# Narrower low-part products and later waits in the PE code of the spatial mix, the attention logits and the weighted values

A Trainium2 kernel in raw Bass, reviewed for correctness before it was run.

## The reference

~~~python
import jax, jax.numpy as jnp
from jax import lax
import numpy as np
D_MODEL = 1024
BATCH = 1
SEQ = 1024
DEPTH = 2
N_A_LAYERS = DEPTH // 2
N_B_LAYERS = DEPTH - N_A_LAYERS
CHUNK = 128
SGU_WIDTH = D_MODEL
SGU_GROUPS = 8
SGU_GROUP_DIM = SGU_WIDTH // SGU_GROUPS
HEAD_DIM = 64
N_Q_HEADS = D_MODEL // HEAD_DIM
N_KV_HEADS = 4
Q_PER_KV = N_Q_HEADS // N_KV_HEADS
WINDOW = 128
BLOCK = WINDOW
D_FF = ((8 * D_MODEL // 3 + 255) // 256) * 256
CONV_WIDTH = 3
EPS = 1e-6
kernel_name = "yoco_gmlp_swa_sink_convffn"
def rms_norm(x, g):
    xf = x.astype(jnp.float32)
    y = xf * lax.rsqrt(jnp.mean(xf * xf, axis=-1, keepdims=True) + EPS)
    return (y * g.astype(jnp.float32)).astype(x.dtype)
def alibi_slopes(n_heads):
    h = jnp.arange(1, n_heads + 1, dtype=jnp.float32)
    return jnp.exp2(-8.0 * h / n_heads)
def causal_depthwise_conv(h, w, b):
    c = h.shape[-1]
    y = lax.conv_general_dilated(
        h, w[:, None, :].astype(h.dtype), window_strides=(1,),
        padding=[(CONV_WIDTH - 1, 0)], dimension_numbers=("NWC", "WIO", "NWC"),
        feature_group_count=c)
    return y + b.astype(h.dtype)
def conv_ffn(x, g_norm, w_in, conv_w, conv_b, w_out):
    h = rms_norm(x, g_norm)
    hu = causal_depthwise_conv(h @ w_in, conv_w, conv_b)
    gate, up = jnp.split(hu, 2, axis=-1)
    return (jax.nn.silu(gate) * up) @ w_out
def chunked_sgu(x, g_norm, w_in, g_v, w_s, b_s, w_out):
    b, s, _ = x.shape
    nc = s // CHUNK
    h = rms_norm(x, g_norm)
    z = jax.nn.gelu(h @ w_in, approximate=False)
    u, v = jnp.split(z, 2, axis=-1)
    v = rms_norm(v, g_v).reshape(b, nc, CHUNK, SGU_GROUPS, SGU_GROUP_DIM)
    tril = jnp.tril(jnp.ones((CHUNK, CHUNK), dtype=bool))
    w_causal = jnp.where(tril[None], w_s, 0).astype(v.dtype)
    sv = jnp.einsum("gts,bnsgc->bntgc", w_causal, v) + b_s.T.astype(v.dtype)[None, None, :, :, None]
    y = u.reshape(b, nc, CHUNK, SGU_GROUPS, SGU_GROUP_DIM) * sv
    return y.reshape(b, s, SGU_WIDTH) @ w_out
def to_band(t):
    b, s, hk, hd = t.shape
    blk = t.reshape(b, s // BLOCK, BLOCK, hk, hd)
    prev = jnp.pad(blk[:, :-1], ((0, 0), (1, 0), (0, 0), (0, 0), (0, 0)))
    return jnp.concatenate([prev, blk], axis=2)
def shared_kv(x, g_kv, w_kv, g_k):
    b, s, _ = x.shape
    kv = rms_norm(x, g_kv) @ w_kv
    k, v = jnp.split(kv, 2, axis=-1)
    k = rms_norm(k.reshape(b, s, N_KV_HEADS, HEAD_DIM), g_k)
    v = v.reshape(b, s, N_KV_HEADS, HEAD_DIM)
    return to_band(k), to_band(v)
def swa_sink_attention(x, k_band, v_band, g_norm, w_q, g_q, sinks, w_o):
    b, s, _ = x.shape
    nb = s // BLOCK
    q = (rms_norm(x, g_norm) @ w_q).reshape(b, s, N_Q_HEADS, HEAD_DIM)
    q = rms_norm(q, g_q).reshape(b, nb, BLOCK, N_KV_HEADS, Q_PER_KV, HEAD_DIM)
    logits = jnp.einsum("bntkgd,bnskd->bnkgts", q, k_band).astype(jnp.float32)
    logits = logits * (HEAD_DIM ** -0.5)
    t_idx = jnp.arange(BLOCK)[:, None]
    j_idx = jnp.arange(2 * BLOCK)[None, :]
    dist = t_idx + BLOCK - j_idx
    in_window = (dist >= 0) & (dist < WINDOW)
    first_blk = (jnp.arange(nb) == 0)[:, None, None] & (j_idx < BLOCK)[None]
    mask = in_window[None] & ~first_blk
    slopes = alibi_slopes(N_Q_HEADS).reshape(N_KV_HEADS, Q_PER_KV)
    bias = -slopes[:, :, None, None] * dist.astype(jnp.float32)[None, None]
    logits = jnp.where(mask[None, :, None, None], logits + bias[None, None], -jnp.inf)
    sink = sinks.astype(jnp.float32).reshape(N_KV_HEADS, Q_PER_KV)[None, None, :, :, None, None]
    m = jnp.maximum(jnp.max(logits, axis=-1, keepdims=True), sink)
    p = jnp.exp(logits - m)
    denom = jnp.sum(p, axis=-1, keepdims=True) + jnp.exp(sink - m)
    p = (p / denom).astype(v_band.dtype)
    o = jnp.einsum("bnkgts,bnskd->bntkgd", p, v_band).reshape(b, s, N_Q_HEADS * HEAD_DIM)
    return o @ w_o
def setup_inputs(seed: int = 0) -> dict:
    key = jax.random.key(seed)
    ks = jax.random.split(key, 20)
    def nrm(k, shape, scale):
        return jax.random.normal(k, shape, jnp.float32) * scale
    def gain(k, shape):
        return 1.0 + 0.1 * jax.random.normal(k, shape, jnp.float32)
    qd = N_Q_HEADS * HEAD_DIM
    return {
        "x": nrm(ks[0], (BATCH, SEQ, D_MODEL), 1.0),
        "a_norm": gain(ks[1], (N_A_LAYERS, D_MODEL)),
        "a_w_in": nrm(ks[2], (N_A_LAYERS, D_MODEL, 2 * SGU_WIDTH), D_MODEL ** -0.5),
        "a_v_norm": gain(ks[3], (N_A_LAYERS, SGU_WIDTH)),
        "a_w_s": nrm(ks[4], (N_A_LAYERS, SGU_GROUPS, CHUNK, CHUNK), CHUNK ** -0.5),
        "a_b_s": gain(ks[5], (N_A_LAYERS, SGU_GROUPS, CHUNK)),
        "a_w_out": nrm(ks[6], (N_A_LAYERS, SGU_WIDTH, D_MODEL), SGU_WIDTH ** -0.5),
        "f_norm": gain(ks[7], (DEPTH, D_MODEL)),
        "f_w_in": nrm(ks[8], (DEPTH, D_MODEL, 2 * D_FF), D_MODEL ** -0.5),
        "f_conv_w": nrm(ks[9], (DEPTH, CONV_WIDTH, 2 * D_FF), CONV_WIDTH ** -0.5),
        "f_conv_b": nrm(ks[10], (DEPTH, 2 * D_FF), 0.02),
        "f_w_out": nrm(ks[11], (DEPTH, D_FF, D_MODEL), D_FF ** -0.5),
        "kv_norm": gain(ks[12], (D_MODEL,)),
        "w_kv": nrm(ks[13], (D_MODEL, 2 * N_KV_HEADS * HEAD_DIM), D_MODEL ** -0.5),
        "k_norm": gain(ks[14], (HEAD_DIM,)),
        "b_norm": gain(ks[15], (N_B_LAYERS, D_MODEL)),
        "b_w_q": nrm(ks[16], (N_B_LAYERS, D_MODEL, qd), D_MODEL ** -0.5),
        "b_q_norm": gain(ks[17], (N_B_LAYERS, HEAD_DIM)),
        "b_sinks": nrm(ks[18], (N_B_LAYERS, N_Q_HEADS), 1.0),
        "b_w_o": nrm(ks[19], (N_B_LAYERS, qd, D_MODEL), qd ** -0.5),
    }
def reference(x, a_norm, a_w_in, a_v_norm, a_w_s, a_b_s, a_w_out,
              f_norm, f_w_in, f_conv_w, f_conv_b, f_w_out,
              kv_norm, w_kv, k_norm,
              b_norm, b_w_q, b_q_norm, b_sinks, b_w_o):
    k_band = None
    v_band = None
    for layer in range(DEPTH):
        if layer < N_A_LAYERS:
            i = layer
            x = x + chunked_sgu(x, a_norm[i], a_w_in[i], a_v_norm[i], a_w_s[i], a_b_s[i], a_w_out[i])
        else:
            j = layer - N_A_LAYERS
            x = x + swa_sink_attention(x, k_band, v_band, b_norm[j], b_w_q[j], b_q_norm[j],
                                       b_sinks[j], b_w_o[j])
        x = x + conv_ffn(x, f_norm[layer], f_w_in[layer], f_conv_w[layer], f_conv_b[layer],
                         f_w_out[layer])
        if layer == N_A_LAYERS - 1:
            k_band, v_band = shared_kv(x, kv_norm, w_kv, k_norm)
    return x
_drawn_inputs = setup_inputs
def setup_inputs(seed=0):
    import zlib
    import numpy as np
    out = dict(_drawn_inputs(seed))
    spreads = {}
    factors = {'f_conv_b': 3.245, 'k_norm': 3.597, 'b_norm': 3.514, 'b_q_norm': 3.514, 'b_sinks': 8.0}
    for name, (base, spread) in spreads.items():
        noise = np.random.default_rng([zlib.crc32(name.encode()), seed]).standard_normal(out[name].shape)
        drawn = base * np.exp(spread * noise) if base else spread * noise
        out[name] = __import__('jax').numpy.asarray(drawn.astype(out[name].dtype))
    for name, factor in factors.items():
        out[name] = (out[name] * factor).astype(out[name].dtype)
    return out
~~~

## The kernel before

This version passed the check below.

Parts that the change does not touch are left out, as marked.

~~~python
from contextlib import ExitStack
import concourse.bass as bass
from concourse import mybir
P = 128
D = 1024
T = 1024
KT = D // P
NCH = T // P
HALF = T // 2
HD = 64
NKV = 4
QPK = 4
FF = 2816
FT = FF // P
PAIRS = FT // 2
HB = 1024
RING = 2
EPS = 1e-6
MASKED = 1e30
ALU = mybir.AluOpType
ACT = mybir.ActivationFunctionType
F32 = mybir.dt.float32
F32R = mybir.dt.float32r
AX_X = mybir.AxisListType.X
COL_A_NORM = 0
COL_F_NORM = COL_A_NORM + KT
COL_KV_NORM = COL_F_NORM + 2 * KT
COL_B_NORM = COL_KV_NORM + KT
COL_A_V = COL_B_NORM + KT
COL_QG = COL_A_V + KT
COL_KG = COL_QG + 1
COL_SINK = COL_KG + 1
COL_CONV = COL_SINK + 16
N_PARAM = COL_CONV + 2 * 4 * 2 * FT
R_BANK = ((6, 7), (2, 5), (6, 7), (2, 5))
SPREAD_AT = {0: 0, 1: 2, 3: 4}
LOADS_BEFORE_KV = 4 * KT // 2
ADDED = (0, 14, 30, 44)
OUTS_A = 2 * KT
COLS_A = D // 512
COLS_ALL = (D + 2 * NKV * HD + D) // 512
TILES_A = KT // 2
BANKS_A = OUTS_A // 2
BANKS_B = BANKS_A + NKV * KT
ARENA = 212800
SUB = 4 * P
FIRST = ((0, 0, 1), (0, 1, 2), (0, 2, 4), (1, 0, 2), (1, 2, 4))
FIRST_AT = {0: 1, 1: 2, 4: 3}
RING_F = 7
LEAD = 5
QUADS = 2 * PAIRS
STEPS = 7 * PAIRS
PLAIN_W = 8
PLAIN_P = 16
FW_IN = PLAIN_W + 7 * (QUADS - 2)
FW = FW_IN + STEPS
PROD_IN = PLAIN_P + 7 * (QUADS - 2)
PROD_F = PROD_IN + STEPS
COPIES = 8 + 2 * (QUADS - 2)
ADDS = 5 * (QUADS - 2)
LOADS_F = QUADS // 2
B11, B21, T1, T4, B22, T2, T3, B12 = range(8)
SUMS = ("S1", "S2", "S3", "S4")
RAW = {"A11": 0, "A12": 1, "A22": 3}
PRODUCTS = {"P1": ("A11", B11, 0, True), "P6": ("S2", T2, 1, True), "P2": ("A12", B21, 0, False),
            "P7": ("S3", T3, 1, False), "P5": ("S1", T1, 2, True), "P4": ("A22", T4, 1, False),
            "P3": ("S4", B22, 2, False)}
ORDER = ("P1", "P6", "P2", "P7", "P5", "P4", "P3")
STEADY = [(q, p) for q in range(2) for p in ORDER]
PLAIN_BANK = (((0, 1), (6, 7)), ((3, 4), (2, 1)))
PLAIN_AT = {(0, 0, 0): 1, (0, 1, 0): 2, (1, 0, 0): 3, (1, 1, 0): 4, (0, 0, 1): 5, (0, 1, 1): 6, (1, 0, 1): 7, (1, 1, 1): 8}
TOKENS_BESIDE = ((), (), (0,), (1,), (2,), (3,), (4, 5), (6, 7))
TAIL = 6 * PAIRS
BANKS_U, BANKS_V = (0, 1, 6, 7), (2, 3, 4, 5)
A12, A11, A21, A22 = range(4)
DIRECT = 10
LG_FIRST = 6
V_SLOTS = ((0, 1), (2, 3), (4, 5), (6,), (7,))
OUT_STEPS = ("P2", "P1", "P5", "P6", "P4", "P7", "P3")
OUT_DIRECT = {0: (0, A12), 1: (PAIRS, A11), 4: (2 * PAIRS, A22)}
OUT_SUMMED = {2: 32, 3: 48, 6: 64}
OUT_TARGETS = (((0, 0, 1),), ((0, 0, 1),), ((1, 0, -1), (1, 4, 1)), ((1, 0, 1),), ((0, 4, 1),),
               ((0, 4, -1), (1, 4, -1)), ((1, 0, 1),))
OUT_ADDS = [(s, d, half, first + d, sign) for s in range(7) for d in range(4) for half, first, sign in OUT_TARGETS[s]]
TOKEN_GROUPS = ((0, 4), (4, 8), (8, PAIRS))
PRIOR = (9, 10, 13, 11, 12, 15, 16)
# ... lines 87 to 105 left out
class Count:
    def __init__(self, start=0):
        self.start, self.n, self.i, self.stride, self.first = start, 0, None, 0, 0
    def add(self, k=1):
        self.n += k
        return self.now()
    def now(self, off=0):
        v = self.start + self.n + off
        return v if self.i is None else self.i * self.stride + v
# ... lines 115 to 123 left out
def build(nc, x_t, w_av, w_au, w_ao, w_f_in, w_f_out, w_kv, w_q, w_o, w_s, b_s, params, c_dram, x_dram, out_t):
    ctx = ExitStack()
    with ctx:
        def sem(name):
            return ctx.enter_context(nc.semaphore(name))
        start = (nc.sbuf_base + 31) // 32 * 32
        plan = [0]
        ctx.enter_context(nc.sbuf_tensor("arena", [P, ARENA // 4], F32))
# ... lines 132 to 229 left out
        banks = ctx.enter_context(nc.psum_tensor("banks", [P, 8, HALF], F32))
# ... lines 231 to 365 left out
        def _(sp):
# ... lines 367 to 374 left out
            def x_load(half, *ks):
                tok = slice(half * HALF, (half + 1) * HALF)
                for k in ks:
                    to = gains_landed if half == 0 and k == 0 else x_landed[half][k // 2]
                    sp.dma_start(xT[:, half, k, :], x_t[k * P:(k + 1) * P, tok]).then_inc(to, 16)
            def first_piece(p):
                slot, k0, k1 = FIRST[p]
# ... lines 382 to 431 left out
            def ffn(layer):
                w0, d0 = FW * layer - 6, FT * layer
                w2, p2 = FW * layer + FW_IN, PROD_F * layer + PROD_IN
                def store(i, r):
                    done = i * 2 + (d0 + 2 - r)
                    to = c_dram[bass.ds(i * 2 + (d0 + r), 1), :, :].rearrange("a p t -> (a p) t")
                    sp.wait_ge(c_done, done)
                    sp.dma_start(to, y_row(1, r)).then_inc(c_stored[r], 16)
                c0, f0 = STEPS * layer, 36 * layer
                def direct(m):
# ... lines 442 to 554 left out
        def _(pool):
# ... lines 556 to 593 left out
            def out_sums(layer):
                p2, w2 = PROD_F * layer + PROD_IN, FW * layer + FW_IN
                sums, s3s = 64 * layer, 32 * layer
                def block(g, b):
                    k0, k1 = TOKEN_GROUPS[g]
                    return w_f_out[layer * PAIRS + k0:layer * PAIRS + k1, :, b * SUB:(b + 1) * SUB].rearrange("k p c -> p k c")
                def tiles(to, g):
                    k0, k1 = TOKEN_GROUPS[g]
                    return to[:, k0:k1, :]
# ... lines 603 to 651 left out
            blk, vds = Count(), Count()
            def q_lower(j, n, off):
                pool.wait_ge(q2_hi_done, blk.now(off))
                nc.gpsimd.tensor_tensor(q2[:, :, 1, :],
                                        q_sb[:, bass.ds(j, 1), n, :].rearrange("p a (h d) -> p (a h) d", d=HD),
                                        q2[:, :, 0, :].bitcast(F32), ALU.subtract).then_inc(q2_ready, 1)
            def v_lower(j, part):
                t = slice(4 * part, 4 * part + 4)
                pool.wait_ge(vd_hi_done, vds.add())
                nc.gpsimd.tensor_tensor(vd_lo[:, t, :, :], twice(vv_sb[:, t, bass.ds(j * HD, HD)]),
                                        vd_hi[:, t, :, :].bitcast(F32), ALU.subtract).then_inc(vd_ready, 1)
            def split(slot):
                pool.wait_ge(w_hi_done[slot], use[slot].add())
                nc.gpsimd.tensor_tensor(w_lo[:, slot, :], w_raw[:, slot, :], w_hi[:, slot, :].bitcast(F32),
                                        ALU.subtract).then_inc(w_ready[slot], 1)
            def probabilities(block, n):
# ... lines 668 to 670 left out
                nc.gpsimd.tensor_tensor(p, p, small[:, 4 + n % 2, 16:20].unsqueeze(2)
                                        .broadcast_to([P, QPK, P * (2 - b0)]), ALU.mult).then_inc(p_done, 1)
            def core(j):
                for n in range(NCH):
# ... lines 675 to 700 left out
        def _(act):
# ... lines 702 to 884 left out
            def ffn(layer, norm):
# ... lines 886 to 888 left out
                conv = COL_CONV + layer * 8 * FT
                def upper(i, n, second=False):
                    q, p = STEADY[n % 14]
                    source = PRODUCTS[p][0]
# ... lines 893 to 905 left out
                def copy(i, q, r, product):
                    act.wait_ge(prod_full, product)
                    act.wait_ge(taps_done, i * 4 + (k0 + 2 * q - 2 - r))
                    nc.scalar.activation(z_part(q, r, 0), banks[:, 3 * q, :], ACT.Copy).then_inc(z_copied, 1)
                def tap(i, q, r, plain=False):
                    if plain:
                        act.wait_ge(z_copied, COPIES * layer + PLAIN_AT[q, r, 1])
# ... lines 913 to 924 left out
                def silu(i, r):
                    act.wait_ge(taps_done, i * 4 + (k0 + 2 - r))
                    nc.scalar.activation(y_row(0, r), y_row(0, r), ACT.Silu).then_inc(silu_done, 1)
                def body(i, more=True, second=False):
                    for q in range(2):
                        n = 7 * q
# ... lines 931 to 1091 left out
            o_outs = Count(BANKS_A)
            def q_copy(off, bank=6):
                act.wait_ge(qT_full, blk.now(off))
                nc.scalar.activation(qT[:, :, :].rearrange("p h t -> p (h t)"), flat(bank, 1),
                                     ACT.Copy).then_inc(qT_done, 1)
            def p_upper(m, off=0):
                st = slice(1 if m == 0 else 0, 2)
                act.wait_ge(pT_full, blk.now(off - 1))
                nc.scalar.activation(pT_hi[:, m % 2, st, :], banks[:, 2 + st.start:4, :],
                                     ACT.Copy).then_inc(pT_hi_done, 1)
            def o_upper(m, off=0):
                act.wait_ge(o_full, blk.now(off - 2))
                o_ps = banks[:, 7, :].rearrange("p (m e t) -> p m e t", m=2, e=2)
                for e in range(2):
                    last = nc.scalar.activation(o_hi[m // 4][e * HD:(e + 1) * HD, :, m % 4 * P:(m % 4 + 1) * P],
                                                o_ps[e * HD:(e + 1) * HD, :, e, :], ACT.Copy)
                last.then_inc(o_hi_done, 1)
            def v_upper(j, part):
                t = slice(4 * part, 4 * part + 4)
                nc.scalar.activation(vd_hi[:, t, :, :], twice(vv_sb[:, t, bass.ds(j * HD, HD)]),
                                     ACT.Copy).then_inc(vd_hi_done, 1)
            def keys_upper(bank=0):
                act.wait_ge(kT_full, grp.add())
                nc.scalar.activation(kT_hi[:, :], flat(bank, 2), ACT.Copy,
                                     scale=small[:, 5, 0:1]).then_inc(kT_hi_done, 1)
            def biases(j):
                for h in range(QPK):
# ... lines 1119 to 1224 left out
        def _(dve):
# ... lines 1226 to 1452 left out
            def ffn(layer, norm, beside, ending):
# ... lines 1454 to 1462 left out
                aside = nrm[:, 2, 0:HALF]
                def u2(i, q, end, to=None):
                    dve.wait_ge(prod_full, end)
                    dve.wait_ge(z_copied, i * 4 + (m0 + 2 * q + 1))
# ... lines 1467 to 1477 left out
                def c21(i, q, end):
                    dve.wait_ge(prod_full, end)
                    nc.vector.tensor_tensor(z_part(q, 1, 0), banks[:, 3 * q + 1, :], z_part(q, 1, 0),
                                            ALU.subtract).then_inc(z_added, 1)
                def c12(i, q, end, part=None):
                    dve.wait_ge(prod_full, end)
                    nc.vector.tensor_tensor(z_part(q, 0, 1), banks[:, 3 * q + 2, :],
                                            z_part(q, 0, 1) if part is None else part,
                                            ALU.subtract).then_inc(z_added, 1)
                def tap_1(i, q, r):
                    dve.wait_ge(tap_first, i * 4 + (k0 + 2 * q + 2 - r))
                    y, z = y_row(q, r), z_row(q, r)
                    link(nc.vector.scalar_tensor_tensor(
# ... lines 1491 to 1499 left out
                def product(i, r):
                    dve.wait_ge(silu_done, i * 2 + (d0 + 2 - r))
                    dve.wait_ge(taps_done, i * 4 + (k0 + 4 - r))
                    nc.vector.tensor_tensor(y_row(1, r), y_row(1, r), y_row(0, r), ALU.mult).then_inc(c_done, 1)
                def second_quads():
# ... lines 1505 to 1524 left out
                    tap_2(0, 1, 0)
                    dve.wait_ge(taps_done, k0 + 4)
                    u2(1, 1, end_1 + 2)
                    lower(1, 11)
# ... lines 1529 to 1540 left out
                    for n in (16, 17, 18):
                        lower(1, n)
                def body(i, more=True, early=False):
                    for q in range(2):
                        n = 7 * q
# ... lines 1546 to 1754 left out
            sums, sink_exp = small[:, 7, 0:4], small[:, 7, 4:8]
            def p_lower(m, off=0):
                st = slice(1 if m == 0 else 0, 2)
                dve.wait_ge(pT_hi_done, blk.now(off - 1))
                nc.vector.tensor_tensor(pT_lo[:, m % 2, st, :], banks[:, 2 + st.start:4, :],
                                        pT_hi[:, m % 2, st, :].bitcast(F32), ALU.subtract).then_inc(pT_ready, 1)
            def o_lower(m, off=0):
                dve.wait_ge(o_hi_done, blk.now(off - 2))
                o_ps = banks[:, 7, :].rearrange("p (m e t) -> p m e t", m=2, e=2)
                for e in range(2):
# ... lines 1765 to 1773 left out
            def keys_lower(bank=0):
                dve.wait_ge(kT_hi_done, grp.add())
                nc.vector.scalar_tensor_tensor(out=kT_lo[:, :], in0=flat(bank, 2), scalar=small[:, 5, 0:1],
                                               in1=kT_hi[:, :].bitcast(F32), op0=ALU.mult,
                                               op1=ALU.subtract).then_inc(kT_ready, 1)
            def values(half):
                n = slice(4 * half, 4 * half + 4)
# ... lines 1781 to 1784 left out
            def core(j):
                sinks = par[:, COL_SINK + j * QPK:COL_SINK + (j + 1) * QPK]
                dve.wait_ge(bias_done, grp.now())
                for n in range(NCH):
                    block, more = NCH * j + n, j + 1 < NKV
# ... lines 1790 to 1873 left out
        def _(pe):
# ... lines 1875 to 1892 left out
            def h_wait(norm, half, k):
                pe.wait_ge(h_ready[k % 2], 8 * norm_at(norm) + 4 * half + k // 2 + 1)
            def three(out, w_h, w_l, m_h, m_l, start, stop, **kw):
                nc.tensor.matmul(out, w_h, m_h, start=start, stop=False, **kw)
                nc.tensor.matmul(out, w_h, m_l, start=False, stop=False, **kw)
                return nc.tensor.matmul(out, w_l, m_h, start=False, stop=stop, **kw)
            cols = [Count(1), Count(1)]
            def h_tile(h, k, n):
                if isinstance(h, list):
                    return h[n // 4][:, k, n % 4 * P:(n % 4 + 1) * P]
                return h[:, k, n * P:(n + 1) * P]
            def columns(s, h_hi, h_lo, norm=None, beside={}, pieces=False):
                pe.wait_ge(cols_free[s], cols[s].now())
                def first_set(k):
                    kh, k4 = k // 4, k % 4
                    w = slice(k4 * 256, (k4 + 1) * 256)
                    to = [banks[:, 4 * s + n // 2, n % 2 * 256:(n % 2 + 1) * 256] for n in range(4)]
                    for n in range(4):
                        nc.tensor.matmul(to[n], h_hi[:, k, n * P:(n + 1) * P], w_hi[:, kh, w],
                                         start=k == 0 and n % 2 == 0, stop=False, skip_group_check=True)
                    h_wait(norm, 0, k)
                    for n in range(4):
                        nc.tensor.matmul(to[n], h_lo[:, k, n * P:(n + 1) * P], w_hi[:, kh, w], start=False, stop=False,
                                         skip_group_check=True)
                    if k in FIRST_AT:
                        pe.wait_ge(first_ready, FIRST_AT[k])
                    elif k in (2, 6):
                        pe.wait_ge(w_ready[kh], 1)
                    for n in range(4):
                        mm = nc.tensor.matmul(to[n], h_hi[:, k, n * P:(n + 1) * P], w_lo[:, kh, w], start=False,
                                              stop=k == KT - 1, skip_group_check=True)
                    return mm
                def piece(n, k):
                    bank, c0, kh, k4 = 4 * s + n // 2, n % 2 * 256, k // 4, k % 4
                    return three(banks[:, bank, c0:c0 + 256], h_tile(h_hi, k, n), h_tile(h_lo, k, n),
                                 w_hi[:, kh, k4 * 256:(k4 + 1) * 256], w_lo[:, kh, k4 * 256:(k4 + 1) * 256],
                                 k == 0 and n % 2 == 0, k == KT - 1, skip_group_check=True)
                for half in range(2):
                    for kh in range(2):
# ... lines 1932 to 1966 left out
            def rows_half(slot, s, half, h_hi, h_lo, signal=None):
                tok = slice(half * HALF, (half + 1) * HALF)
                for k in range(KT):
                    mm = three(banks[:, 2 * s + half, :], w_hi[:, slot, k * P:(k + 1) * P],
                               w_lo[:, slot, k * P:(k + 1) * P], h_hi[:, k, tok], h_lo[:, k, tok],
                               k == 0, k == KT - 1)
                if half:
                    mm.then_inc(tile_full[s], 1)
                    tiles[s].add()
                elif signal is not None:
                    mm.then_inc(signal, 1)
            def rows_around(slot, s, between, signal=None):
                pe.wait_ge(w_ready[slot], use[slot].add())
                if tiles[s].some():
                    pe.wait_ge(tile_free[s], tiles[s].now())
                rows_half(slot, s, 0, h_hi_a, h_lo_a, signal)
                between()
                rows_half(slot, s, 1, h_hi_a, h_lo_a)
            outs = [Count() for _ in range(2)]
            def out_bank(b, pieces):
                if outs[b].some():
                    pe.wait_ge(out_free[b], outs[b].now())
                for n, (w_h, w_l, m_h, m_l) in enumerate(pieces):
                    mm = three(banks[:, 4 + b, :], w_h, w_l, m_h, m_l, n == 0, n == len(pieces) - 1)
                mm.then_inc(out_full[b], 1)
                outs[b].add()
            def pair_out(b, slot, d, c_hi, c_lo):
                out_bank(b, [(w_hi[:, slot, k * 512 + d * P:k * 512 + (d + 1) * P],
                              w_lo[:, slot, k * 512 + d * P:k * 512 + (d + 1) * P],
                              c_hi[:, k, :], c_lo[:, k, :]) for k in range(2)])
            pe.wait_ge(ones_done, 1)
            columns(0, h_hi_a, h_lo_a, 0, {(1, 5): lambda: mean(0, 0, 7)}, True)
            def spreads_0():
                spread(0, 0)
                spread(0, 1)
            columns(1, h_hi_a, h_lo_a, None, {(0, 2): lambda: mean(0, 1, 14), (1, 3): lambda: pe.wait_ge(rec_done, 2)})
            columns(0, h_hi_a, h_lo_a)
            columns(1, h_hi_a, h_lo_a, None, {(0, 2): spreads_0, (1, 3): lambda: pe.wait_ge(rows_kept, 2)})
            pe.wait_ge(cols_free[0], cols[0].now())
            g_n = Count()
            def mix(g):
                pe.wait_ge(vn_ready, g_n.now(1))
                if g_n.some():
                    pe.wait_ge(mix_free, g_n.now())
                w = wst[:, bass.ds(g, 1), :, :].rearrange("p g a t -> p (g a t)")
                for n in range(NCH):
                    to = banks[:, 4 + n // 2, n % 2 * 256:(n % 2 + 1) * 256]
                    nc.tensor.matmul(to, vn_hi[:, n, :], w, start=True, stop=False)
                    mm = nc.tensor.matmul(to, vn_lo[:, n, :], w, start=False, stop=True)
                mm.then_inc(mix_full, 1)
                g_n.add()
            rows(0, 0, h_hi_a, h_lo_a)
            rows_around(1, 1, lambda: mix(0))
            def u_body(i):
                mix(i * 2 + 1)
                rows(0, 0, h_hi_a, h_lo_a)
                mix(i * 2 + 2)
                rows(1, 1, h_hi_a, h_lo_a)
            loop(0, 2, [(use[0], 1), (use[1], 1), (tiles[0], 1), (tiles[1], 1), (g_n, 2)], u_body)
            mix(5)
            rows(0, 0, h_hi_a, h_lo_a)
            mix(6)
            rows_around(1, 1, lambda: mix(7), u_half)
            pe.wait_ge(mix_free, KT)
            def o_step(s, half, k):
                tok = slice(half * HALF, (half + 1) * HALF)
                mm = three(banks[:, 4 + s, :], w_hi[:, s, k * P:(k + 1) * P], w_lo[:, s, k * P:(k + 1) * P],
                           h_hi_a[:, k, tok], h_lo_a[:, k, tok], k == 0, k == KT - 1)
                if k == KT - 1:
                    mm.then_inc(out_full[s], 1)
            def o_tile(s, half, first=False):
                pe.wait_ge(w_ready[s], use[s].add())
                pe.wait_ge(out_free[s], outs[s].now())
                for k in range(KT):
                    if first:
                        pe.wait_ge(y_ready, KT + k + 1)
                    o_step(s, half, k)
                outs[s].add()
            pe.wait_ge(w_ready[0], use[0].add())
            use[1].add()
            for s in range(2):
                outs[s].add()
            for k in range(KT - 1):
                pe.wait_ge(y_ready, k + 1)
                o_step(0, 0, k)
            pe.wait_ge(w_ready[1], use[1].now())
            for k in range(4):
                o_step(1, 0, k)
            pe.wait_ge(y_ready, KT)
            o_step(0, 0, KT - 1)
            for k in range(4, KT):
# ... lines 2058 to 2068 left out
            def ffn(layer, norm):
# ... lines 2070 to 2072 left out
                def plain(q, half, kh):
# ... lines 2074 to 2076 left out
                    for k in range(4):
                        pe.wait_ge(t_hi_done, 32 * layer + operand_at(t, k))
                        for r in range(2):
                            b, f = 4 * q + 2 * kh + r, slice(k * P, (k + 1) * P)
                            to = banks[:, PLAIN_BANK[q][half][r], :]
                            nc.tensor.matmul(to, plain_hi[b][:, f], t_hi[t][:, k, :], start=kh == 0 and k == 0,
                                             stop=False, skip_group_check=True)
                            nc.tensor.matmul(to, plain_lo[b][:, f], t_hi[t][:, k, :], start=False, stop=False,
                                             skip_group_check=True)
                        pe.wait_ge(t_ready, r0 + operand_at(t, k))
                        for r in range(2):
                            b, f = 4 * q + 2 * kh + r, slice(k * P, (k + 1) * P)
                            mm = nc.tensor.matmul(banks[:, PLAIN_BANK[q][half][r], :], plain_hi[b][:, f],
                                                  t_lo[t][:, k, :], start=False, stop=kh == 1 and k == 3,
                                                  skip_group_check=True)
                            if k == 3:
                                mm.then_inc(prod_full, 1)
# ... lines 2094 to 2104 left out
                plain(1, 1, 1)
                def part(n, q, p, k):
                    t, bank, start = PRODUCTS[p][1:]
                    f = slice(k * P, (k + 1) * P)
                    return three(banks[:, 3 * q + bank, :], fw_hi[n % RING_F][:, f], fw_lo[n % RING_F][:, f],
                                 t_hi[t][:, k, :], t_lo[t][:, k, :], start and k == 0, k == 3,
                                 skip_group_check=True)
                def operands(i, n):
                    pe.wait_ge(fw_ready, i * 14 + (w0 + n + 1))
                evicted = {(0, "P1"): (0, 0, 0), (0, "P6"): (1, 1, 1), (0, "P5"): (1, 0, 1),
                           (1, "P1"): (1, 0, 0), (1, "P6"): (1, 1, 0)}
                for n in range(14):
# ... lines 2117 to 2126 left out
                    for k in range(4):
                        if q == 0:
                            pe.wait_ge(t_ready, r0 + operand_at(PRODUCTS[p][1], k))
                        mm = part(n, q, p, k)
                    mm.then_inc(prod_full, 1)
                def body(i):
                    for n in range(14):
# ... lines 2134 to 2149 left out
                        for k in range(4):
                            mm = part(n, q, p, k)
                        mm.then_inc(prod_full, 1)
                with pe.Fori(2, PAIRS) as i:
                    body(i)
                c0, a0 = STEPS * layer, 36 * layer
                def out_step(n):
# ... lines 2157 to 2166 left out
                    for d in range(4):
                        if s >= 2 and k == 0:
                            pe.wait_ge(f_added, a0 + added(s - 2, d))
                        f, to = slice(d * P, (d + 1) * P), banks[:, (BANKS_U, BANKS_V)[s % 2][d], :]
                        nc.tensor.matmul(to, hi[:, f], tok_hi[n % 3], start=k == 0 and s not in (3, 5), stop=False,
                                         skip_group_check=True)
                        nc.tensor.matmul(to, hi[:, f], tok_lo[n % 3], start=False, stop=False, skip_group_check=True)
                    pe.wait_ge(fw_ready, w2 + n + 1)
                    for d in range(4):
                        f, to = slice(d * P, (d + 1) * P), banks[:, (BANKS_U, BANKS_V)[s % 2][d], :]
                        mm = nc.tensor.matmul(to, lo[:, f], tok_hi[n % 3], start=False, stop=k == PAIRS - 1,
                                              skip_group_check=True)
                        if k == PAIRS - 1 and d < 3:
                            mm.then_inc(f_full, 1)
                    mm.then_inc(prod_full, 1)
                for n in range(STEPS):
                    out_step(n)
            ffn(0, 1)
            pe.wait_ge(f_added, added(6, 1))
            columns(0, h_hi_b, h_lo_b, 2, {(1, 3): lambda: mean(2, 0, ADDED[2] + 7),
                                           (1, 5): lambda: mean(2, 1, ADDED[2] + 14)})
            pe.wait_ge(rec_done, 2 * 2 + 2)
            blk, grp = Count(), Count()
            def keys_first():
                pe.wait_ge(consts_done, 2)
                pe.wait_ge(cols_free[1], cols[1].now())
                keys_transpose(4)
            def v_slot(half, slot):
                kh, n = slot // 4, 4 * half + slot % 4
                to = banks[:, 6 - 2 * half + slot % 4 // 2, n % 2 * 256:(n % 2 + 1) * 256]
                for k in range(4 * kh, 4 * kh + 4):
                    w = slice(k % 4 * 256, (k % 4 + 1) * 256)
                    mm = three(to, h_tile(h_hi_b, k, n), h_tile(h_lo_b, k, n), w_hi[:, kh, w], w_lo[:, kh, w],
                               k == 0 and n % 2 == 0, k == KT - 1, skip_group_check=True)
                if half and slot == 3:
                    mm.then_inc(cols_half, 1)
                elif slot == 7:
                    mm.then_inc(cols_full[1], 1)
            def q_transpose(off, bank=6):
                pe.wait_ge(q2_ready, blk.now(off))
                for h in range(QPK):
                    mm = nc.tensor.transpose(banks[:, bank, h * P:(h + 1) * P],
                                             q2[:, h, :, :].rearrange("p a d -> p (a d)").bitcast(F32),
                                             ident[:, :])
                mm.then_inc(qT_full, 1)
            def logits(n, off):
                pe.wait_ge(qT_done, blk.now(off))
                if n:
                    pe.wait_ge(lg_done, blk.now(off - 1))
                k0 = max(n - 1, 0) * P
                for h in range(QPK):
                    to = banks[:, h // 2, h % 2 * 256:(h % 2 + 1) * 256]
                    nc.tensor.matmul(to, qT[:, h, :], kT_hi[:, k0:k0 + 256], start=True, stop=False)
                    mm = nc.tensor.matmul(to, qT[:, h, :], kT_lo[:, k0:k0 + 256], start=False, stop=True)
                mm.then_inc(lg_full, 1)
            def weighted(m, off=0, wait_o=True):
                pe.wait_ge(pT_ready, blk.now(off - 1))
                if wait_o:
                    pe.wait_ge(o_ready, blk.now(off - 2))
                if m in (0, 4):
                    pe.wait_ge(vd_ready, grp.now() * 2 - (1 if m == 0 else 0))
                keys = (1,) if m == 0 else (0, 1)
                for b in keys:
                    v = m - 1 + b
                    mm = three(banks[:, 7, :], vd_hi[:, v, :, :].rearrange("p a d -> p (a d)"),
                               vd_lo[:, v, :, :].rearrange("p a d -> p (a d)"),
                               pT_hi[:, m % 2, b, :], pT_lo[:, m % 2, b, :], b == keys[0], b == 1)
                mm.then_inc(o_full, 1)
            def p_transpose(block, m, prior=True):
                pe.wait_ge(p_done, blk.now())
                if prior:
                    pe.wait_ge(pT_ready, blk.now(-1))
                for b in ((1,) if m == 0 else (0, 1)):
                    for h in range(QPK):
                        mm = nc.tensor.transpose(banks[:, 2 + b, h * P:(h + 1) * P],
                                                 lg_of(block)[:, m % 2, h, b, :], ident[:, :])
                mm.then_inc(pT_full, 1)
            def attn_out(half, dt):
                pair_out(dt % 2, dt // 4, dt % 4, o_hi[half], o_lo[half])
            def step_out(n, which):
                half, dt = step_outs(n)[which]
                if which == 0:
                    if n == 1 or n == 7:
                        slot = 1 if n == 1 else 0
                        pe.wait_ge(w_ready[slot], use[slot].add())
                    if n == 3 or n == 7:
                        pe.wait_ge(o_ready, blk.now(-3))
                attn_out(half, dt)
            def keys_transpose(bank=0):
                pe.wait_ge(kdup_done, grp.add())
                for n in range(NCH):
                    mm = nc.tensor.transpose(banks[:, bank + n // 4, n % 4 * P:(n % 4 + 1) * P],
                                             kdup[:, n, :, :].rearrange("p a d -> p (a d)"), ident[:, :])
                mm.then_inc(kT_full, 1)
            def core(j):
                for n in range(NCH):
                    block, more = NCH * j + n, j + 1 < NKV
                    last = n == NCH - 1
                    if block == 1:
                        pe.wait_ge(cols_free[1], 1 + COLS_ALL)
                    if more or not last:
                        q_transpose(2, 2 if block == 0 else 6)
                    if block < len(V_SLOTS):
                        for slot in V_SLOTS[block]:
                            v_slot(1, slot)
                    if j == 0 and last:
                        pe.wait_ge(cols_free[1], 2 + COLS_ALL)
                    if j or last:
                        step_out(n, 0)
                        step_out(n, 1)
                    if last and more:
                        pe.wait_ge(lg_done, blk.now(1))
                        keys_transpose()
                    if j == 0 and not last:
                        logits(n + 1, 2)
                    if block:
                        p_transpose(block - 1, (n - 1) % NCH, block > 1)
                    if j and not last:
                        logits(n + 1, 2)
                    if block >= 2:
                        weighted((n - 2) % NCH, 0, block > 2)
                    if last and more:
                        pe.wait_ge(kT_ready, grp.now())
                        logits(0, 2)
                    blk.add()
            columns(1, h_hi_b, h_lo_b)
            columns(0, h_hi_b, h_lo_b)
            columns(1, h_hi_b, h_lo_b)
            columns(0, h_hi_b, h_lo_b, None, {(0, 4): keys_first})
            pe.wait_ge(cols_free[1], cols[1].now())
            for kh in range(2):
                pe.wait_ge(w_ready[kh], use[kh].add())
                for n in range(4):
                    v_slot(0, 4 * kh + n)
                    if (kh, n) == (1, 2):
                        pe.wait_ge(cols_free[0], cols[0].now())
                        q_transpose(1, 2)
            pe.wait_ge(kT_ready, grp.now())
            logits(0, 1)
            for j in range(NKV):
                core(j)
            step_out(0, 0)
            step_out(0, 1)
            p_transpose(NCH * NKV - 1, 7)
            weighted(6)
            blk.add()
            step_out(1, 0)
            step_out(1, 1)
            weighted(7)
            blk.add()
            step_out(2, 0)
            step_out(2, 1)
            pe.wait_ge(o_ready, blk.now(-2))
            for dt in range(KT):
                attn_out(1, dt)
                if dt == 3:
                    mean(3, 0, ADDED[3] + 7)
                if dt == 5:
                    spread(3, 0)
            ffn(1, 3)
def kernel(**inputs):
    import numpy as np
    import concourse.bacc as bacc
    from concourse.bass_utils import run_bass_kernel_spmd
    a = {k: np.asarray(v) for k, v in inputs.items()}
    def by_features(w):
        return w.reshape(KT, P, -1, P).transpose(2, 1, 0, 3).reshape(-1, P, HB)
    def by_columns(w):
        return w.reshape(2, 4, P, -1, 256).transpose(3, 0, 2, 1, 4).reshape(-1, P, HB)
    def by_inputs(w):
        return w.reshape(-1, 2, P, 2, 512).transpose(0, 3, 2, 1, 4).reshape(-1, P, HB)
    def by_quads(w):
        return w.reshape(2, 4, P, 2, PAIRS, 2, P).transpose(4, 3, 2, 5, 0, 1, 6).reshape(-1, P, 4 * SUB)
    def by_blocks(w):
        b = w.reshape(2, PAIRS, P, 2, 512)
        return np.stack([b[1, :, :, 0], b[0, :, :, 0], b[0, :, :, 1], b[1, :, :, 1]], 2).reshape(PAIRS, P, 4 * SUB)
    def per_tile(g):
        return g.reshape(-1, P).T
    conv = [per_tile(c) for layer in range(2) for c in (*a["f_conv_w"][layer], a["f_conv_b"][layer])]
    params = np.concatenate(
        [per_tile(a["a_norm"]), per_tile(a["f_norm"]), per_tile(a["kv_norm"]), per_tile(a["b_norm"]),
         per_tile(a["a_v_norm"]), np.tile(a["b_q_norm"].reshape(HD, 1), (2, 1)),
         np.tile(a["k_norm"].reshape(HD, 1), (2, 1)), np.tile(a["b_sinks"].reshape(1, -1), (P, 1)), *conv], 1)
# ... lines 2350 to 2363 left out
    }
    nc = bacc.Bacc("TRN2", target_bir_lowering=False, num_devices=1)
    feeds, args = {}, []
    for name, array in arrays.items():
        feeds[f"in_{name}"] = np.ascontiguousarray(array)
        args.append(nc.dram_tensor(f"in_{name}", array.shape, F32, kind="ExternalInput").ap())
    args.append(nc.dram_tensor("c_scratch", (2 * FT, P, T), F32).ap())
    args.append(nc.dram_tensor("x_scratch", (2, P, KT, HALF), F32).ap())
    args.append(nc.dram_tensor("out_t", (D, T), F32, kind="ExternalOutput").ap())
# ... lines 2373 to 2376 left out
~~~

## The change

The change trims TensorE work and lets it start sooner. The spatial mix drops the low-times-low product by running `vn_lo` against only the first half of the weight row. The logits of each group's first block cover only the 128 keys that exist for it. The logits and the weighted sum issue every product that needs only the high parts first, and wait for `kT_lo` and `pT_lo` just before the products that read them.

~~~diff
--- before.py
+++ after.py
@@ -2009,11 +2009,13 @@
                 if g_n.some():
                     pe.wait_ge(mix_free, g_n.now())
                 w = wst[:, bass.ds(g, 1), :, :].rearrange("p g a t -> p (g a t)")
                 for n in range(NCH):
-                    to = banks[:, 4 + n // 2, n % 2 * 256:(n % 2 + 1) * 256]
-                    nc.tensor.matmul(to, vn_hi[:, n, :], w, start=True, stop=False)
-                    mm = nc.tensor.matmul(to, vn_lo[:, n, :], w, start=False, stop=True)
+                    c = n % 2 * 256
+                    nc.tensor.matmul(banks[:, 4 + n // 2, c:c + 256], vn_hi[:, n, :], w, start=True, stop=False,
+                                     skip_group_check=True)
+                    mm = nc.tensor.matmul(banks[:, 4 + n // 2, c:c + P], vn_lo[:, n, :], w[:, 0:P], start=False,
+                                          stop=True, skip_group_check=True)
                 mm.then_inc(mix_full, 1)
                 g_n.add()
             rows(0, 0, h_hi_a, h_lo_a)
             rows_around(1, 1, lambda: mix(0))
@@ -2212,26 +2214,38 @@
             def logits(n, off):
                 pe.wait_ge(qT_done, blk.now(off))
                 if n:
                     pe.wait_ge(lg_done, blk.now(off - 1))
-                k0 = max(n - 1, 0) * P
+                k0, wide = max(n - 1, 0) * P, P * (2 if n else 1)
+                if n == 0:
+                    pe.wait_ge(kT_hi_done, grp.now())
+                to = [banks[:, h // 2, h % 2 * 256:h % 2 * 256 + wide] for h in range(QPK)]
                 for h in range(QPK):
-                    to = banks[:, h // 2, h % 2 * 256:(h % 2 + 1) * 256]
-                    nc.tensor.matmul(to, qT[:, h, :], kT_hi[:, k0:k0 + 256], start=True, stop=False)
-                    mm = nc.tensor.matmul(to, qT[:, h, :], kT_lo[:, k0:k0 + 256], start=False, stop=True)
+                    nc.tensor.matmul(to[h], qT[:, h, :], kT_hi[:, k0:k0 + wide], start=h % 2 == 0, stop=False,
+                                     skip_group_check=True)
+                if n == 0:
+                    pe.wait_ge(kT_ready, grp.now())
+                for h in range(QPK):
+                    mm = nc.tensor.matmul(to[h], qT[:, h, :], kT_lo[:, k0:k0 + wide], start=False, stop=True,
+                                          skip_group_check=True)
                 mm.then_inc(lg_full, 1)
             def weighted(m, off=0, wait_o=True):
-                pe.wait_ge(pT_ready, blk.now(off - 1))
+                pe.wait_ge(pT_hi_done, blk.now(off - 1))
                 if wait_o:
                     pe.wait_ge(o_ready, blk.now(off - 2))
                 if m in (0, 4):
                     pe.wait_ge(vd_ready, grp.now() * 2 - (1 if m == 0 else 0))
                 keys = (1,) if m == 0 else (0, 1)
+                def v_of(part, b):
+                    return part[:, m - 1 + b, :, :].rearrange("p a d -> p (a d)")
                 for b in keys:
-                    v = m - 1 + b
-                    mm = three(banks[:, 7, :], vd_hi[:, v, :, :].rearrange("p a d -> p (a d)"),
-                               vd_lo[:, v, :, :].rearrange("p a d -> p (a d)"),
-                               pT_hi[:, m % 2, b, :], pT_lo[:, m % 2, b, :], b == keys[0], b == 1)
+                    nc.tensor.matmul(banks[:, 7, :], v_of(vd_hi, b), pT_hi[:, m % 2, b, :], start=b == keys[0],
+                                     stop=False)
+                    nc.tensor.matmul(banks[:, 7, :], v_of(vd_lo, b), pT_hi[:, m % 2, b, :], start=False, stop=False)
+                pe.wait_ge(pT_ready, blk.now(off - 1))
+                for b in keys:
+                    mm = nc.tensor.matmul(banks[:, 7, :], v_of(vd_hi, b), pT_lo[:, m % 2, b, :], start=False,
+                                          stop=b == 1)
                 mm.then_inc(o_full, 1)
             def p_transpose(block, m, prior=True):
                 pe.wait_ge(p_done, blk.now())
                 if prior:
@@ -2285,9 +2299,8 @@
                         logits(n + 1, 2)
                     if block >= 2:
                         weighted((n - 2) % NCH, 0, block > 2)
                     if last and more:
-                        pe.wait_ge(kT_ready, grp.now())
                         logits(0, 2)
                     blk.add()
             columns(1, h_hi_b, h_lo_b)
             columns(0, h_hi_b, h_lo_b)
@@ -2300,9 +2313,8 @@
                     v_slot(0, 4 * kh + n)
                     if (kh, n) == (1, 2):
                         pe.wait_ge(cols_free[0], cols[0].now())
                         q_transpose(1, 2)
-            pe.wait_ge(kT_ready, grp.now())
             logits(0, 1)
             for j in range(NKV):
                 core(j)
             step_out(0, 0)
~~~

## The check

The check is the build for the chip, then a run in the instruction-level simulator with its race detector on. The run must end, and the outputs must be finite and agree with the reference within bounds. The ways it can end:

A. it passes
B. a data race: two accesses to the same memory (SBUF, PSUM or DRAM) that nothing orders, a PSUM bank conflict among them
C. a semaphore race: a wait that different increments can meet, or an increment or clear that is not ordered with a wait and can change what the wait sees
D. deadlock or hang: instructions wait on each other for ever, whether the build finds the cycle, the simulator stops, or the run times out
E. NaN or inf turns up in an output or on the way
F. wrong values: finite, but they differ from the reference by more than the check allows
G. a read of memory that was never written or still holds another tile's data, or an access out of bounds
H. the build refuses the kernel: no space, an operand or instruction that the hardware rules do not allow, or a check of the builder such as low-precision accumulation
I. the chip stops the program with an error

## The review, before the run

**Least trusted: banks 0 and 1 at a group change.** In `core`, when `last and more`, PE runs `keys_transpose()` with its default `bank=0`. The next group's eight transposed key tiles fill banks 0 and 1. These banks have two readers:
- ScalarE's `keys_upper` reads `flat(bank, 2)` and signals `kT_hi_done`.
- VectorE's `keys_lower` waits on `kT_hi_done`, reads `flat(bank, 2)` again as `in0`, and signals `kT_ready`.

`logits(0, 2)` at the end of the same trip writes `banks[:, h // 2, ...]`, which is also banks 0 and 1. The old `pe.wait_ge(kT_ready, grp.now())` before it did two jobs. It made `kT_lo` valid, and it told PE that VectorE had finished reading the banks.

Now the `kT_hi` products start after `pe.wait_ge(kT_hi_done, grp.now())`, and `kT_ready` is awaited only after four of them. The event that releases `keys_lower` therefore also releases the overwriting matmuls. Heads 0 and 1 write bank 0 and heads 2 and 3 write bank 1, over the keys still needed for `kT_lo`.

**Can another wait close the gap?** Take block 7, where PE's `blk` is 7.
- `lg_done >= 8` comes before the transpose, so it says nothing of `keys_lower`.
- `p_transpose(6, 6)` waits `p_done >= 7` and `pT_ready >= 6`.
- `weighted(5)` waits `pT_hi_done >= 6`, `o_ready >= 5` and `pT_ready >= 6`.
- `logits(0, 2)` waits `qT_done >= 9`, a ScalarE copy.

`pT_ready >= 6`, through `p_lower` of block 5, and `o_ready >= 5`, through `o_lower` of block 4, come late from VectorE. They would help only if VectorE ran `keys_lower` before that `p_lower` or that `o_lower`. That part of VectorE's `core` is not shown. The transpose that `p_lower` reads and the products that `o_lower` reads are ready from the previous trip, and `p_transpose` and `weighted` need their results, while `keys_lower` waits on a fresh transpose and a ScalarE copy. `p_lower` and `o_lower` first is the natural order, and then nothing orders the read before the write. This happens at three group changes (blocks 7, 15, 23).

The first group is safe. `keys_first` calls `keys_transpose(4)`, so its keys lie in banks 4 and 5, and banks 0 and 1 were freed by `pe.wait_ge(cols_free[0], cols[0].now())`. `v_slot(1, ...)` reuses banks 4 and 5 only after the inner `kT_ready` wait.

**Logits, written bits.** `start=h % 2 == 0` clears each bank once. The odd head then finds clear bits and overwrites, and the low products accumulate. The Trainium skill's PSUM page gives the whole 2 KiB bank as the cleared region, so a 128-column start suffices.

**Logits, width at n = 0.** Own keys sit in columns 0..127. `p_transpose` uses only `b = 1` there, and the Pool code uses `2 - b0` blocks, so the reader should not need columns 128..255.

**Weighted.** `pT_hi_done` at `blk.now(off - 1)` matches the count that `p_lower` awaits. `o_ready` still guards bank 7. The first product has `start`, the last has `stop`, and `pT_lo` is read only after `pT_ready`. Block 0 with `keys = (1,)` works. The next writer of the same `pT_hi` slot follows a later PE transpose, so it is ordered.

**Mix.** `vn_hi` writes all 256 columns with `start`, and `vn_lo` adds into the first 128. The second half-bank's `start` clears only bits, after the first half is finished. If slot 0 of `wst` is the high part, as the layout suggests, only low-times-low is lost, which is negligible. `skip_group_check` covers the unequal widths.

**Counts and hangs.** No increment is added or removed. `kT_hi_done` gains a second waiter, which is harmless. PE awaits nothing whose producer needs a later PE instruction. No new buffer is allocated, and slicing an access pattern after `rearrange` is already done with `o_ps`.

Chances: A 19, B 72, C 1, D 1, E 1, F 3, G 1, H 2, I 0.

Forecast: B.

## The result

The version failed with a data race.

~~~text
PsumBankConflict: PSUM bank conflict (core 0): PE WRITE(banks) and the earlier DVE READ(banks) both use PSUM bank 0, partitions 0-31, and nothing orders them: the earlier instruction is DVE instruction #1076 and engine PE is only synchronized with DVE instructions through #1071. Two engines may not access one 2048-byte PSUM bank within the same 32-partition quadrant at the same time, reads included and whether or not their bytes overlap (here partitions 0-127 on DVE and 0-127 on PE): the bank is one single-ported RAM per partition and the hardware does not arbitrate. On trn2 the NEFF runs to completion and NRT reports TRAINIUM_NC_ERROR_TYPE_PSUM_COLLISION (NRT_EXEC_COMPLETED_WITH_ERR, code 1004), a colliding read can return corrupted data and a colliding Activation or DVE write is mostly dropped; measured for every pairing of a PE write, an Activation read or write and a DVE read or write in one block, clean across quadrants and across banks. Order the two with a semaphore wait, or put them on different banks. (neuron-cc's scheduler fences such pairs, in a pass concourse does not run; Tile serializes the accesses to each PSUM bank.)
Prior Instruction I-5982 : DVE TensorScalarPtr wait:S[kT_hi_done]>=2 out=[dt.float32r@kT_lo_128_set:[[1024, 128], [1, 1024]]] in=[dt.float32@banks_set:[[4096, 128], [1, 1024]], dt.float32@small_53_set+160:[[256, 128], [1, 1]], dt.float32@kT_hi_127_set:[[1024, 128], [1, 1024]]] op0=AluOpType.mult reverse0=False op1=AluOpType.subtract reverse1=False apply_transpose=False is_tensor_scalar_addr=False is_scalar_tensor_tensor=True is_tensor_tensor_scan=False negate_second_output=False  update:S[kT_ready]++1
Current Instruction I-12615 :  PE Matmult wait:S[kT_hi_done]>=2 out=[dt.float32@banks_set:[[4096, 128], [1, 128]]] in=[dt.float32r@kT_hi_127_set:[[1024, 128], [1, 128]], dt.float32r@qT_129_set:[[512, 128], [1, 128]]] start_tensor_calc=True stop_tensor_calc=False tile_size=(128, 128) tile_position=(0, 0) 
~~~

## The repair

A later version passed the same check. Against the failing version:

~~~diff
--- before.py
+++ after.py
@@ -2210,29 +2210,22 @@
                     mm = nc.tensor.transpose(banks[:, bank, h * P:(h + 1) * P],
                                              q2[:, h, :, :].rearrange("p a d -> p (a d)").bitcast(F32),
                                              ident[:, :])
                 mm.then_inc(qT_full, 1)
             def logits(n, off):
                 pe.wait_ge(qT_done, blk.now(off))
                 if n:
                     pe.wait_ge(lg_done, blk.now(off - 1))
                 k0, wide = max(n - 1, 0) * P, P * (2 if n else 1)
-                if n == 0:
-                    pe.wait_ge(kT_hi_done, grp.now())
-                to = [banks[:, h // 2, h % 2 * 256:h % 2 * 256 + wide] for h in range(QPK)]
                 for h in range(QPK):
-                    nc.tensor.matmul(to[h], qT[:, h, :], kT_hi[:, k0:k0 + wide], start=h % 2 == 0, stop=False,
-                                     skip_group_check=True)
-                if n == 0:
-                    pe.wait_ge(kT_ready, grp.now())
-                for h in range(QPK):
-                    mm = nc.tensor.matmul(to[h], qT[:, h, :], kT_lo[:, k0:k0 + wide], start=False, stop=True,
-                                          skip_group_check=True)
+                    to = banks[:, h // 2, h % 2 * 256:h % 2 * 256 + wide]
+                    nc.tensor.matmul(to, qT[:, h, :], kT_hi[:, k0:k0 + wide], start=True, stop=False)
+                    mm = nc.tensor.matmul(to, qT[:, h, :], kT_lo[:, k0:k0 + wide], start=False, stop=True)
                 mm.then_inc(lg_full, 1)
             def weighted(m, off=0, wait_o=True):
                 pe.wait_ge(pT_hi_done, blk.now(off - 1))
                 if wait_o:
                     pe.wait_ge(o_ready, blk.now(off - 2))
                 if m in (0, 4):
                     pe.wait_ge(vd_ready, grp.now() * 2 - (1 if m == 0 else 0))
                 keys = (1,) if m == 0 else (0, 1)
                 def v_of(part, b):
@@ -2294,32 +2287,34 @@
                     if j == 0 and not last:
                         logits(n + 1, 2)
                     if block:
                         p_transpose(block - 1, (n - 1) % NCH, block > 1)
                     if j and not last:
                         logits(n + 1, 2)
                     if block >= 2:
                         weighted((n - 2) % NCH, 0, block > 2)
                     if last and more:
+                        pe.wait_ge(kT_ready, grp.now())
                         logits(0, 2)
                     blk.add()
             columns(1, h_hi_b, h_lo_b)
             columns(0, h_hi_b, h_lo_b)
             columns(1, h_hi_b, h_lo_b)
             columns(0, h_hi_b, h_lo_b, None, {(0, 4): keys_first})
             pe.wait_ge(cols_free[1], cols[1].now())
             for kh in range(2):
                 pe.wait_ge(w_ready[kh], use[kh].add())
                 for n in range(4):
                     v_slot(0, 4 * kh + n)
                     if (kh, n) == (1, 2):
                         pe.wait_ge(cols_free[0], cols[0].now())
                         q_transpose(1, 2)
+            pe.wait_ge(kT_ready, grp.now())
             logits(0, 1)
             for j in range(NKV):
                 core(j)
             step_out(0, 0)
             step_out(0, 1)
             p_transpose(NCH * NKV - 1, 7)
             weighted(6)
             blk.add()
             step_out(1, 0)
~~~

## Which parts matter

Each of these was run through the same check:

- only the part of the repair at lines 2219 to 2229 (from `if n == 0:`) of the failing version: failed with a data race ("PsumBankConflict: PSUM bank conflict (core 0): Activation READ(banks) and the earlier PE WRITE(banks) both use PSUM bank 0, partitions 0-31, and nothing orders them: the earlier instruction is PE instruction #5857 and engine Activation is only synchronized with PE instructions through #5839. Two engines may not access one 2048-byte PSUM bank within the same 32-partition quadrant at the same time, reads included and whether or not their bytes overlap (here partitions 0-127 on PE and 0-127 on Activation): the bank is one single-ported RAM per partition and")
- only the part of the repair at lines 2303 to 2303 (from `logits(0, 2)`) of the failing version: passed the check
- only the part of the repair at lines 2317 to 2317 (from `logits(0, 1)`) of the failing version: failed with a data race, as before

## Why

**The lines.** At the last trip of a group, `core` runs `keys_transpose()` with its default `bank=0`, so the next group's key tiles land in banks 0 and 1. Two engines then read those banks:
- ScalarE's `keys_upper` reads `flat(bank, 2)` and signals `kT_hi_done`.
- VectorE's `keys_lower` waits for `kT_hi_done`, reads `flat(bank, 2)` again as `in0`, and signals `kT_ready`.

`logits(0, 2)` at the end of the same trip overwrites the same banks, since its output is `banks[:, h // 2, ...]`.

Before the change, `pe.wait_ge(kT_ready, grp.now())` stood in front of that call. It declared `kT_lo` valid, and it also told PE that VectorE's read of banks 0 and 1 was over. The change moved this wait behind the `kT_hi` products and put `pe.wait_ge(kT_hi_done, grp.now())` in front of them. The `kT_hi` products need nothing from `kT_lo`, but their output banks still held the keys that `kT_lo` is made from.

**The message.** The earlier instruction is the VectorE operation of `keys_lower`. It waits for `kT_hi_done>=2`, reads 1024 columns of `banks`, and updates `kT_ready`. The later one is a PE matmul of `qT` with `kT_hi`, 128 columns wide, which also waits for `kT_hi_done>=2`.

On PE, `grp` becomes 1 in `keys_first` and 2 in the last trip of `core(0)`. The pair is therefore at the first group change, in `logits(0, 2)`. The output has no offset and `start_tensor_calc=True`, which is head 0. Both instructions are released by the same event. PE's other waits order it only after VectorE instruction #1071, and the read is #1076.

**The repair.** The line that counts is the `pe.wait_ge(kT_ready, grp.now())` put back before `logits(0, 2)` in `core`. That part alone passed. It is a cure: the message shows that the reading instruction itself performs `S[kT_ready]++1`, so the wait means the read has finished before PE writes.

The wait restored before `logits(0, 1)` has nothing to do with this fault. Alone it failed as before. The first group's keys lie in banks 4 and 5 through `keys_transpose(4)`, which `logits(0, 1)` does not write.

The part that rewrites the body of `logits` does not remove the fault. Alone it failed with another conflict on bank 0, between an earlier PE write and an Activation read. It deletes both inner waits while the outer ones are still missing, so neither reader of the new keys is awaited before the logits. The read is probably that of `keys_upper`, but the printed part of the message does not name it.

The narrower `mix`, the 128-column logits, `start=h % 2 == 0` and the reordered `weighted` are not involved. All of them remain in the version that passed with the single wait.

**Not settled.** The runs do not show whether `kT_lo` took wrong values in the simulator. They also do not show the conflict at the second and third group changes, because the check stopped at the first.

## On a chip

Yes, when the two accesses meet in time: the Trainium skill's PSUM page says that a TensorE write and a VectorE read in one bank and quadrant raise `PSUM_COLLISION`, with status 1004, and that the read can return wrong data. Even without a collision, a matmul that overwrites the keys before `keys_lower` has read them would give a wrong `kT_lo`; this follows from the code. How often PE would arrive early enough depends on timing, and no chip run is shown.

## The review in hindsight

The forecast was right, and the review named the pair that the message reports. The deciding step was to see that the old wait "did two jobs" and that "The event that releases `keys_lower` therefore also releases the overwriting matmuls."

It then listed, with their values, the `lg_done` wait before the transpose and the other PE waits between the transpose and the `kT_hi` products, to see whether one closed the gap. The remaining doubt was VectorE's order of `p_lower`, `o_lower` and `keys_lower`, which is in lines left out. The message settles it: PE is synchronized only through #1071, and the read is #1076.

The clearance of the first group, on the ground that `keys_first` uses banks 4 and 5, also held. Restoring only the wait before `logits(0, 1)` changed nothing. The `mix`, width and `weighted` changes it cleared all remain in the version that passed with one wait.

## What to carry to other kernels

When a wait is moved later because the first instructions do not read the data it announces, also ask which reads of their output bank it kept ahead of them. A semaphore raised by an instruction that reads PSUM announces a result and also the end of that one read; it says nothing of another engine's read of the same bank that the raising engine has not waited for, as `kT_hi_done` shows here. Where two engines read one bank in turn, the next writer must be ordered after the last reader, not just after the first. Check each call site on its own: here the same early start was harmless for keys in banks 4 and 5 and a race for keys in banks 0 and 1.
